# A change to a kernel

A Trainium2 kernel in raw Bass. Each change is traced through the code before it is run; then its result is given, and at the end why.

## The inputs

From the reference program:

~~~python
D_MODEL = 1024
BATCH = 1
SEQ = 512
DEPTH = 1
CHUNK = 64
Q_BLOCK = 128
ROPE_THETA = 500000.0
NORM_EPS = 1e-6
A_HEADS = 8
A_HEAD_DIM = 64
IDX_HEADS = 8
IDX_DIM = 64
TOPK_KEYS = 256
B_HEADS = 4
B_QK_DIM = 64
B_V_DIM = 2 * B_QK_DIM
ROT_DIM = A_HEAD_DIM // 4
N_EXPERTS = 32
TOP_EXPERTS = 4
D_EXPERT = 1024
SWIGLU_LIMIT = 7.0
SWIGLU_ALPHA = 1.702
MOE_BLOCK = 128
SPLITS = (A_HEADS * A_HEAD_DIM,
          A_HEAD_DIM,
          A_HEAD_DIM,
          IDX_HEADS * IDX_DIM,
          IDX_DIM,
          IDX_HEADS,
          B_HEADS * 2 * B_QK_DIM,
          B_HEADS * 2 * B_QK_DIM,
          B_HEADS * B_V_DIM)
D_IN = sum(SPLITS)
SPLIT_OFFSETS = np.cumsum(SPLITS)[:-1].tolist()
D_MIX = A_HEADS * A_HEAD_DIM + B_HEADS * B_V_DIM
kernel_name = 'hybrid_dsa_diffattn_moe_block'
_drawn_inputs = setup_inputs
def setup_inputs(seed: int = 0) -> dict:
    key = jax.random.key(seed)
    ks = jax.random.split(key, 24)
    f32 = jnp.float32
    L = DEPTH
    nrm = lambda k, shape, scale: jax.random.normal(k, shape, f32) * scale
    gain = lambda k, shape: 1.0 + 0.02 * jax.random.normal(k, shape, f32)
    x = jax.random.normal(ks[0], (BATCH, SEQ, D_MODEL), f32)
    offsets = jax.random.randint(ks[1], (BATCH, 1), 0, 4096) * CHUNK
    positions = (offsets + jnp.arange(SEQ)[None, :]).astype(jnp.int32)
    return {
        'x': x,
        'positions': positions,
        'g_attn': gain(ks[2], (L, D_MODEL)),
        'w_in': nrm(ks[3], (L, D_MODEL, D_IN), D_MODEL ** -0.5),
        'g_qa': gain(ks[4], (L, A_HEAD_DIM)),
        'g_ka': gain(ks[5], (L, A_HEAD_DIM)),
        'g_idx_k': gain(ks[6], (L, IDX_DIM)),
        'lambda_q1': nrm(ks[7], (L, B_QK_DIM), 0.1),
        'lambda_k1': nrm(ks[8], (L, B_QK_DIM), 0.1),
        'lambda_q2': nrm(ks[9], (L, B_QK_DIM), 0.1),
        'lambda_k2': nrm(ks[10], (L, B_QK_DIM), 0.1),
        'g_qb': gain(ks[11], (L, B_QK_DIM)),
        'g_kb': gain(ks[12], (L, B_QK_DIM)),
        'g_subln': gain(ks[13], (L, B_V_DIM)),
        'w_o': nrm(ks[14], (L, D_MIX, D_MODEL), D_MIX ** -0.5),
        'g_ffn': gain(ks[15], (L, D_MODEL)),
        'w_router': nrm(ks[16], (L, D_MODEL, N_EXPERTS), D_MODEL ** -0.5),
        'b_router': nrm(ks[17], (L, N_EXPERTS), 0.01),
        'w_gu': nrm(ks[18], (L, N_EXPERTS, D_MODEL, 2 * D_EXPERT), D_MODEL ** -0.5),
        'b_gu': nrm(ks[19], (L, N_EXPERTS, 2 * D_EXPERT), 0.02),
        'w_down': nrm(ks[20], (L, N_EXPERTS, D_EXPERT, D_MODEL), D_EXPERT ** -0.5),
        'b_down': nrm(ks[21], (L, N_EXPERTS, D_MODEL), 0.02),
    }
def setup_inputs(seed=0):
    import zlib
    import numpy as np
    out = dict(_drawn_inputs(seed))
    spreads = {}
    factors = {'g_qa': 4.275,
     'g_ka': 6.712,
     'lambda_k2': 12.84,
     'b_gu': 5.723,
     'b_down': 6.583,
     'b_router': 3.193,
     'g_kb': 2.79}
    for name, (base, spread) in spreads.items():
        noise = np.random.default_rng([zlib.crc32(name.encode()), seed]).standard_normal(out[name].shape)
        drawn = base * np.exp(spread * noise) if base else spread * noise
        out[name] = __import__('jax').numpy.asarray(drawn.astype(out[name].dtype))
    for name, factor in factors.items():
        out[name] = (out[name] * factor).astype(out[name].dtype)
    return out
~~~

## The kernel

This version passes the check below. Parts that the changes do not touch are left out, as marked.

~~~python
import math
from contextlib import ExitStack
import numpy as np
import concourse.bass as bass
from concourse import mybir
ALU = mybir.AluOpType
ACT = mybir.ActivationFunctionType
AX = mybir.AxisListType
F32 = mybir.dt.float32
F32R = mybir.dt.float32r
BF16 = mybir.dt.bfloat16
I32 = mybir.dt.int32
U32 = mybir.dt.uint32
P = 128
SEQ, D = 512, 1024
T = SEQ // P
KD = D // P
# ... lines 18 to 20 left out
HA, HI, HB, HD = 8, 8, 4, 64
# ... lines 22 to 24 left out
E, TOPE, DE = 32, 4, 1024
LIMIT, ALPHA = 7.0, 1.702
LAM_INIT = 0.8 - 0.6 * math.exp(0.0)
FAR = 2 ** 14
# ... lines 29 to 40 left out
WIDTH = [sum(n for _, n in c[1]) for c in CHUNKS] + [512, 512]
ITEMS = [(c, t) for c in range(len(CHUNKS)) for t in range(T) if not (CHUNKS[c][0] == "iq" and t == 0)]
# ... lines 43 to 131 left out
def number(kinds, count=lambda st: 1):
    at, out = 0, {}
    for st in PLAN:
        if st[0] in kinds:
# ... lines 136 to 146 left out
SCORE = number(("iscore", "score"))
PROD = number(("turn_p",))
HEADED = [u for u in range(len(ITEMS)) if has_heads(u)]
NORMED = [u for u in HEADED if CHUNKS[ITEMS[u][0]][0] != "iq"]
N_TOPK_SCORES = HI * (T - 1)
NG, ND = KD, KD // 2
NCH = NG + ND
# ... lines 154 to 159 stand in the diff
          w_gu, b_gu, w_down, b_down, out):
    with ExitStack() as ctx:
        at = {"free": 16512}
        def place(name, shape, dt, offset=None):
            size = int(np.prod(shape[1:])) * mybir.dt.size(dt)
            size = -(-size // 32) * 32
            if offset is None:
                offset = at["free"]
                at["free"] += size
            return nc.alloc_sbuf_tensor_at(name, shape, dt, offset=offset).ap()
        def sem(name):
            return ctx.enter_context(nc.semaphore(name))
        base = at["free"]
        W0 = place("W0", [P, 2, KD, 512], F32R)
        QA = place("QA", [P, HA, SEQ], F32R)
        W1 = place("W1", [P, 2, KD, 512], F32R)
        HT = place("HT", [P, 2, KD, SEQ], F32R)
        QB = place("QB", [P, 2 * HB, SEQ], F32R)
# ... lines 178 to 180 left out
        VB = place("VB", [P, T, 512], F32)
        VA = place("VA", [P, T, HD], F32)
        raw = place("raw", [P, 4, 512], F32)
        sq = place("sq", [P, 2, 512], F32)
        work = place("work", [P, T - 1, SEQ], F32)
        rel = place("rel", [P, 2, SEQ], F32)
        maskA = place("maskA", [P, T, SEQ], BF16)
        kept = at["free"]
        xs = place("xs", [P, T, D], F32, offset=base + 32768)
        squares = place("squares", [P, T, D], F32, offset=base + 49152)
        KB = W0
        IQ = QB
# ... lines 193 to 202 left out
        whl = place("whl", [P, HL, 2, 2048], F32R, offset=base + 49152)
# ... lines 204 to 211 stand in the diff
        xg1 = place("xg1", [P, D], F32, offset=o_qb + 45056)
        ysb = place("ysb", [P, D], F32, offset=o_qb + 50176)
        xg0 = place("xg0", [P, D], F32, offset=o_qb + 54272)
        xg = [xg0, xg1]
        oh = place("oh", [P, 2, T, P], BF16, offset=o_qb + 82944)
# ... lines 217 to 224 stand in the diff
        gden = place("gden", [P, T, E], F32, offset=o_qb + 62464)
        kef = place("kef", [P, T, E], F32, offset=o_qb + 62976)
        ident = place("ident", [P, P], F32)
# ... lines 228 to 260 left out
        iota = place("iota", [P, P], F32)
# ... lines 262 to 270 stand in the diff
        passed = place("passed", [P, 2 * E], U32)
# ... lines 272 to 278 stand in the diff
        GU, DN, TP = 0, 4, 6
# ... lines 280 to 288 left out
        dve_step = sem("dve_step")
# ... lines 290 to 311 left out
        score_ps = sem("score_ps")
# ... lines 313 to 328 left out
        x1_root = sem("x1_root")
# ... lines 330 to 335 left out
        picked = sem("picked")
# ... lines 337 to 342 stand in the diff
        chunk_hi = sem("chunk_hi")
        chunk_lo = sem("chunk_lo")
        chunk_used = sem("chunk_used")
        slots_ok = sem("slots_ok")
        pick_ok = sem("pick_ok")
        idx_ps = sem("idx_ps")
        idx_ok = sem("idx_ok")
        gates_ok = sem("gates_ok")
        gate_ps = sem("gate_ps")
# ... lines 352 to 359 stand in the diff
        xT_hi = sem("xT_hi")
# ... lines 361 to 369 left out
        yrow_ok = sem("yrow_ok")
        scattered = sem("scattered")
        round_step = sem("round_step")
        def rows_of(t):
            return slice(t * P, (t + 1) * P)
# ... lines 375 to 390 left out
        def split_w_lo(eng, m):
# ... lines 392 to 394 left out
            eng.tensor_tensor(b[:, 1], piece(m), b[:, 0].bitcast(F32), ALU.subtract).then_inc(w_lo, 1)
# ... lines 396 to 418 left out
        def wait_raw(eng, u):
            v = u - 4
            if v >= 0 and has_heads(v):
                eng.wait_ge(heads_lo, HEADED.index(v) + 1)
        def wait_stack(eng, u):
            k = HEADED.index(u)
            last = k - 1 if is_key(u) or (k and is_key(HEADED[k - 1])) else k - 2
# ... lines 426 to 428 left out
        def turned_heads(u, j):
            t = ITEMS[u][1]
            cols = rows_of(t)
# ... lines 432 to 438 left out
            dst = {"iq": IQ, "aq": QA, "bq": QB}[name]
# ... lines 440 to 465 left out
        def is0(r):
            return isinstance(r, int) and r == 0
        def after(eng, s, value):
            if not (isinstance(value, int) and value <= 0):
                eng.wait_ge(s, value)
# ... lines 471 to 474 left out
        def chunks():
            for i in range(E + 1):
                for c in range(NG if i < E else 0):
                    yield i, c
                for c in range(NG, NCH if i else NG):
# ... lines 480 to 482 left out
        def chunk_src(e, c):
            if c < NG:
                return w_gu[0, e, c * P:(c + 1) * P, :]
            return w_down[0, e].rearrange("(q j p) n -> q p j n", q=ND, j=2)[c - NG]
        def slot_ps(j):
# ... lines 488 to 493 stand in the diff
            after(eng, chunk_lo, PER_ROUND * r + n - RAW + 1)
            eng.dma_start(w if c < NG else w.rearrange("p (j n) -> p j n", j=2), chunk_src(e, c)) \
               .then_inc(landed[n % RAW], 16)
        def split_hi(act, r, e, c):
            n = chunk_no(e, c)
            act.wait_ge(landed[n % RAW], 16 * (PER_ROUND // RAW * r + n // RAW + 1))
            after(act, chunk_used, PER_ROUND * r + n - HL + 1)
            act.activation(whl[:, n % HL, 0, :], wraw[n % RAW], ACT.Copy).then_inc(chunk_hi, 1)
        def split_lo(eng, r, e, c):
            n = chunk_no(e, c)
            eng.wait_ge(chunk_hi, done(r, e, c))
            eng.tensor_tensor(whl[:, n % HL, 1, :], wraw[n % RAW], whl[:, n % HL, 0, :].bitcast(F32),
                              ALU.subtract).then_inc(chunk_lo, 1)
# ... lines 507 to 514 left out
        def _(sp):
            for t in range(T):
                sp.dma_start(xs[:, t, :], x[0, rows_of(t), :]).then_inc(x_in[t], 16)
            for m in range(4 * (WO + 2)):
# ... lines 519 to 528 left out
                if m == 3:
                    for dst, row in small:
                        sp.dma_start(dst, row, allow_slow_non_contiguous=True).then_inc(small_in, 16)
# ... lines 532 to 534 left out
            for t in range(T):
                if t >= 1:
                    sp.wait_ge(logit_ps, t)
                if t == T - 1:
                    sp.wait_ge(score_ps, SCORE["all"])
                    for h in range(2):
                        sp.dma_start(bg_raw[E * h:E * h + E, 0:2 * DE], b_gu[0]).then_inc(bg_in, 16)
                        sp.dma_start(bg_raw[E * h:E * h + E, 2 * DE:3 * DE], b_down[0]).then_inc(bg_in, 16)
                sp.dma_start(xres, x[0, rows_of(t), :]).then_inc(xres_in, 16)
# ... lines 544 to 547 left out
                sp.dma_start(out[0, rows_of(t), :], x1).then_inc(rows_out, 16)
                sp.wait_ge(h2_ok, t + 1)
                sp.dma_start(hd[rows_of(t), :], h2).then_inc(rows_out, 16)
# ... lines 551 to 559 left out
        def _(pool):
            steps = [0]
            def link(ins):
                steps[0] += 1
                ins.then_inc(pool_step, 1)
                pool.wait_ge(pool_step, steps[0])
            link(pool.memset(ident, 0.0))
            link(pool.affine_select(out=ident, in_=ident, compare_op=ALU.not_equal, fill=1.0, base=0,
                                    pattern=[[-1, P]], channel_multiplier=1))
            link(pool.tensor_copy(identb, ident))
# ... lines 570 to 575 left out
            link(pool.affine_select(out=tri, in_=ones, compare_op=ALU.is_gt, fill=0.0, base=0,
                                    pattern=[[1, P]], channel_multiplier=-1))
# ... lines 578 to 586 stand in the diff
            link(pool.affine_select(out=pick, in_=pick, compare_op=ALU.not_equal, fill=1.0, base=-E,
                                    pattern=[[-1, E + 1]], channel_multiplier=1))
# ... lines 589 to 591 left out
            for st in PLAN:
# ... lines 593 to 596 left out
                elif st[0] == "norm" and st[1] in NORMED:
                    u = st[1]
                    _, view = heads_of(u)
                    pool.wait_ge(scaled, NORMED.index(u) + 1)
                    pool.tensor_tensor(view, view, gain_of(u), ALU.mult).then_inc(gained, 1)
                elif st[0] == "sums" and st[1] in NORMED:
                    u = st[1]
                    n, _ = heads_of(u)
                    k = NORMED.index(u)
# ... lines 606 to 612 left out
                elif st[0] == "mix_norm":
                    pool.wait_ge(yroot, st[1] + 1)
                    link(pool.tensor_tensor(yB, yB, rstd[:, 4, 0:HB].unsqueeze(2)
# ... lines 616 to 621 stand in the diff
            pool.wait_ge(logit_ok, T)
            pool.memset(xg[0], 0.0).then_inc(xg_clear, 1)
# ... lines 624 to 628 left out
            def gather(r, j):
                pool.wait_ge(idx_ok, E * r + j + 1)
                after(pool, xT_ps, 2 * E * r + 2 * max(j - 1, 0))
                if not is0(r):
                    pool.tensor_tensor(passed[:, j:j + 1], zero, zero, ALU.add).then_inc(passed_ok, 1)
# ... lines 634 to 656 stand in the diff
        def _(act):
            act.dma_start(gcol, g_attn[0].rearrange("(k p) -> p k", p=P), allow_slow_non_contiguous=True) \
# ... lines 659 to 663 left out
            for st in PLAN:
# ... lines 665 to 687 left out
                elif kind == "proj":
# ... lines 689 to 692 left out
                    dst = raw[:, u % 4, 0:n] if has_heads(u) else VB[:, ITEMS[u][1], :]
# ... lines 694 to 697 left out
                elif kind == "split_heads":
# ... lines 699 to 707 left out
                    else:
                        act.activation(stk[:, k % 2, 0:n, 0:HD], view, ACT.Copy).then_inc(heads_hi, 1)
                elif kind == "turn_heads":
                    u = st[1]
                    if name_of(u) == "bq":
                        act.wait_ge(score_ps, N_TOPK_SCORES)
                    if name_of(u) == "bk":
                        act.wait_ge(projected, ITEM_NO[(WO - 2, T - 1)] + 1)
                    for j in range(turns_in(st)):
                        g = TURN[st] + j
                        act.wait_ge(turned, g + 1)
                        dst = turned_heads(u, j)[1]
# ... lines 720 to 722 left out
                        act.activation(dst, src, ACT.Copy).then_inc(turn_read[g % 2], 1)
                elif kind == "iscore":
                    v, w = SCORE[st], keys_of(st[1])
                    act.wait_ge(score_ps, v + 1)
# ... lines 727 to 774 left out
                elif kind == "turn_y":
                    t = st[1]
                    for j in range(2):
# ... lines 778 to 781 left out
                        act.activation(yT[:, 0, 4 * j:4 * j + 4, :],
                                       tbank(g).rearrange("p (k n) -> p k n", k=4), ACT.Copy) \
                           .then_inc(hi_ok, 1)
                elif kind == "setup":
                    act.wait_ge(angles, 1)
                    act.activation(sinr[:, :, HALF:ROT], ang, ACT.Sin).then_inc(sines, 1)
                    act.activation(cosr[:, :, 0:HALF], cyc, ACT.Sin).then_inc(sines, 1)
# ... lines 789 to 794 stand in the diff
                    act.wait_ge(acc_ps, T)
# ... lines 796 to 800 left out
                elif kind == "turn_h2":
# ... lines 802 to 807 left out
                    act.activation(h2T[:, 4 * j:4 * j + 4, :], tbank(g + j)
                                   .rearrange("p (k n) -> p k n", k=4), ACT.Copy).then_inc(turn_read[0], 1)
# ... lines 810 to 812 left out
            def slots(r, j):
                if is0(r) and j == 0:
# ... lines 815 to 817 left out
                after(act, gate_ps, E * r + j - 1 if j or not is0(r) else 0)
                after(act, slots_ok, E * r + j)
# ... lines 820 to 822 left out
                act.wait_ge(ohd_ok, E * r + j + 1)
# ... lines 824 to 833 stand in the diff
                    act.wait_ge(xT_ps, 2 * E * r + 2 * j + b + 1)
                    act.activation(xT[:, 0, 4 * b:4 * b + 4, :],
                                   ps[:, TP + b, :].rearrange("p (k n) -> p k n", k=4), ACT.Copy) \
                       .then_inc(xT_hi, 1)
            def turn_a_hi(r, e):
                after(act, chunk_used, PER_ROUND * r if e == 0 else done(r, e - 1, NCH - 1))
                for b in range(2):
                    act.wait_ge(aT_ps, 2 * E * r + 2 * e + b + 1)
                    act.activation(aT[:, 0, 4 * b:4 * b + 4, :],
                                   ps[:, TP + b, :].rearrange("p (k n) -> p k n", k=4), ACT.Copy) \
                       .then_inc(aT_hi, 1)
            def sigmoid(r, e):
                act.wait_ge(chunk_used, done(r, e, NG - 1))
                after(act, act_ok, E * r + e)
                act.activation(acts[:, 0, :].rearrange("p (a n) -> p a n", a=2), ps[:, GU:GU + 2, :], ACT.Sigmoid,
                               scale=ALPHA).then_inc(sig_ok, 1)
# ... lines 850 to 869 stand in the diff
                        pick_gu(r, 1)
                sigmoid(r, 0)
                turn_x_hi(r, 1)
                for i in range(1, E):
                    for c in range(NG):
# ... lines 875 to 880 left out
                            slots(r, i + 2)
# ... lines 882 to 889 stand in the diff
                    if i + 1 < E:
                        turn_x_hi(r, i + 1)
                    split_hi(act, r, i - 1, NCH - 1)
# ... lines 893 to 899 stand in the diff
            more_rounds(act, act_round)
        @block.vector
        def _(dve):
            steps = [0]
            def link(ins):
                steps[0] += 1
                ins.then_inc(dve_step, 1)
                dve.wait_ge(dve_step, steps[0])
            dve.wait_ge(x_sum, T)
            dve.tensor_scalar(ss[:, 4, 0:T], ss[:, 3, 0:T], 1.0 / D, EPS, ALU.mult, ALU.add).then_inc(x_mean, 1)
            for st in PLAN:
                kind = st[0]
                if kind == "turn_h":
                    k, g = st[1], TURN[st]
                    dve.wait_ge(hi_ok, SPLIT[st] + 1)
                    dve.scalar_tensor_tensor(out=HT[:, 1, k, :], in0=tbank(g), scalar=gcol[:, k:k + 1],
                                             in1=HT[:, 0, k, :].bitcast(F32), op0=ALU.mult,
                                             op1=ALU.subtract).then_inc(turn_read[g % 2], 1)
# ... lines 918 to 921 left out
                elif kind == "sums":
# ... lines 923 to 929 left out
                    if u in NORMED:
# ... lines 931 to 938 left out
                        dve.tensor_scalar(ss[:, k % 4, 0:n], ss[:, k % 4, 0:n], 1.0 / HD, EPS, ALU.mult,
                                          ALU.add).then_inc(summed, 1)
# ... lines 941 to 947 left out
                elif kind == "rope":
# ... lines 949 to 951 left out
                    if u in NORMED:
                        dve.wait_ge(gained, NORMED.index(u) + 1)
# ... lines 954 to 964 left out
                elif kind == "split_heads":
# ... lines 966 to 969 left out
                    if is_key(u):
                        for half_ in range(2):
                            cols = slice(half_ * HD, (half_ + 1) * HD)
# ... lines 973 to 979 left out
                elif kind == "iscore":
                    _, t, h = st
                    v, w = SCORE[st], keys_of(t)
                    dst = work[:, t - 1, 0:w]
# ... lines 984 to 1004 left out
                elif kind == "score":
                    n, v = st[1], SCORE[st]
                    t, j = n // 16, n % 16
                    dve.wait_ge(score_ps, v + 1)
# ... lines 1009 to 1024 left out
                elif kind == "mix_b":
# ... lines 1026 to 1028 left out
                    dve.tensor_scalar(ss[:, 4, 0:HB], ss[:, 4, 0:HB], 1.0 / (2 * HD), EPS, ALU.mult,
                                      ALU.add).then_inc(yss, 1)
# ... lines 1031 to 1046 left out
                elif kind == "setup":
# ... lines 1048 to 1052 left out
                    for scale in (2.0 ** 15, 1.0):
                        link(dve.tensor_scalar(cyc, ang, 1.0 / (2 * math.pi * scale), ROUND_BY, ALU.mult, ALU.add))
                        link(dve.tensor_scalar(cyc, cyc, ROUND_BY, None, ALU.subtract))
                        for part in TWO_PI:
                            link(dve.scalar_tensor_tensor(out=ang, in0=cyc, scalar=-part * scale, in1=ang,
                                                          op0=ALU.mult, op1=ALU.add))
                    link(dve.tensor_scalar(ang, ang, PI_BELOW, -PI_BELOW, ALU.min, ALU.max))
                    link(dve.scalar_tensor_tensor(out=cyc, in0=ang, scalar=-1.0, in1=ang, op0=ALU.mult, op1=ALU.max))
                    dve.tensor_scalar(cyc, cyc, -1.0, math.pi / 2, ALU.mult, ALU.add).then_inc(angles, 1)
                    link(dve.tensor_tensor(lamv[:, 0:2, :], lamv[:, 0:2, :], lamv[:, 2:4, :], ALU.mult))
                    dve.tensor_reduce(lams[:, 2:4], lamv[:, 0:2, :], AX.X, ALU.add).then_inc(lam_in, 1)
# ... lines 1064 to 1066 left out
                    link(dve.tensor_tensor(lams[:, 4:5], lams[:, 1:2], lams[:, 0:1], ALU.subtract))
                    link(dve.tensor_scalar(lams[:, 4:5], lams[:, 4:5], -LAM_INIT, None, ALU.add))
                    dve.wait_ge(sines, 2)
                    dve.tensor_scalar(sinr[:, :, 0:HALF], sinr[:, :, HALF:ROT], -1.0, None, ALU.mult)
# ... lines 1071 to 1077 stand in the diff
                                      ALU.subtract).then_inc(bg_ok, 1)
                elif kind == "post":
# ... lines 1080 to 1084 left out
                    dve.tensor_tensor(x1.rearrange("p (a n) -> p a n", a=2), ps[:, ACC:ACC + 2, :],
                                      xres.rearrange("p (a n) -> p a n", a=2), ALU.add).then_inc(x1_ok, 1)
# ... lines 1087 to 1091 left out
                elif kind == "post_norm":
                    t = st[1]
                    dve.wait_ge(x1_root, t + 1)
# ... lines 1095 to 1104 left out
                elif kind == "route":
# ... lines 1106 to 1109 left out
                    dve.tensor_tensor(lg[:, t, :], ps[:, ACC, 0:E], brt, ALU.add).then_inc(logit_ok, 1)
# ... lines 1111 to 1113 left out
            dve.tensor_tensor(gate, top8[:, :, 0:TOPE], top8[:, :, 0:1].to_broadcast([P, T, TOPE]),
                              ALU.subtract).then_inc(gates_in, 1)
# ... lines 1116 to 1124 left out
            link(dve.scalar_tensor_tensor(out=kef, in0=ps[:, TP + 1, 0:T * E].rearrange("p (t e) -> p t e", t=T),
                                          scalar=1.0, in1=selm, op0=ALU.add, op1=ALU.mult))
            link(dve.tensor_scalar(rank[:, :, 0:E], kef, -1.0, None, ALU.add))
            link(dve.tensor_reduce(cmax, ps[:, TP + 1, T * E:(T + 1) * E], AX.X, ALU.max))
            dve.tensor_copy(cnt, cmax).then_inc(routed, 1)
            def spread_gates():
                dve.wait_ge(gates_exp, 1)
                link(dve.tensor_reduce(gsum, gate, AX.X, ALU.add))
                link(dve.reciprocal(gsum, gsum))
                link(dve.tensor_tensor(gate, gate, gsum.unsqueeze(2).to_broadcast([P, T, TOPE]), ALU.mult))
                link(dve.tensor_tensor(onek.rearrange("p t k e -> p (t k) e"),
                                       one.rearrange("p t k e -> p (t k) e"),
# ... lines 1137 to 1142 stand in the diff
                        ins.then_inc(gates_ok, 1)
                    else:
# ... lines 1145 to 1156 stand in the diff
                    dve.wait_ge(xT_hi, 2 * E * r + 2 * j + b + 1)
                    dve.tensor_tensor(xT[:, 1, 4 * b:4 * b + 4, :],
# ... lines 1159 to 1164 stand in the diff
                    dve.tensor_tensor(aT[:, 1, 4 * b:4 * b + 4, :],
                                      ps[:, TP + b, :].rearrange("p (k n) -> p k n", k=4),
                                      aT[:, 0, 4 * b:4 * b + 4, :].bitcast(F32), ALU.subtract) \
                       .then_inc(aT_lo, 1)
            def lin(r, e):
                dve.wait_ge(chunk_used, done(r, e, NG - 1))
                dve.tensor_scalar(acts[:, 1, :].rearrange("p (a n) -> p a n", a=2), ps[:, GU + 2:GU + 4, :],
                                  LIMIT + 1.0, 1.0 - LIMIT, ALU.min, ALU.max).then_inc(lin_ok, 1)
            def activate(r, e):
# ... lines 1174 to 1178 left out
                after(dve, aT_ps, 2 * E * r + 2 * e)
                dve.scalar_tensor_tensor(out=acts[:, 2, :].rearrange("p (a n) -> p a n", a=2),
                                         in0=ps[:, GU:GU + 2, :], scalar=LIMIT,
                                         in1=acts[:, 1, :].rearrange("p (a n) -> p a n", a=2),
                                         op0=ALU.min, op1=ALU.mult).then_inc(act_ok, 1)
# ... lines 1184 to 1190 stand in the diff
                if is0(r):
# ... lines 1192 to 1194 left out
                if is0(r):
                    dve.wait_ge(chunk_lo, 2)
                    split_lo(dve, 0, 0, 2)
# ... lines 1198 to 1203 stand in the diff
                turn_x_lo(r, 1)
                activate(r, 0)
                for i in range(1, E):
                    for c in range(NG):
# ... lines 1208 to 1210 left out
                    for c in range(NG, NCH - 1):
                        split_lo(dve, r, i - 1, c)
                        if c == NG + 1 and i + 2 < E:
# ... lines 1214 to 1226 left out
        def _(pe):
# ... lines 1228 to 1239 left out
            for st in PLAN:
# ... lines 1241 to 1243 left out
                elif kind == "proj":
# ... lines 1245 to 1250 left out
                    dst = ps[:, ACC + u % 2, 0:WIDTH[c]]
# ... lines 1252 to 1257 left out
                elif kind == "turn_heads":
                    u = st[1]
                    pe.wait_ge(heads_lo, HEADED.index(u) + 1)
                    for j in range(turns_in(st)):
                        turn(TURN[st] + j, [s_.bitcast(F32) for s_ in turned_heads(u, j)[0]])
                elif kind == "iscore":
# ... lines 1264 to 1269 left out
                    dst = ps[:, S_BANK + v % 2, 0:w]
                    pe.matmul(dst, IQ[:, h, rows_of(t)], KAI[:, 0, 0, 0:w], start=True, stop=False)
                    pe.matmul(dst, IQ[:, h, rows_of(t)], KAI[:, 0, 1, 0:w], start=False, stop=True) \
                      .then_inc(score_ps, 1)
                elif kind == "score":
# ... lines 1275 to 1280 left out
                    dst = ps[:, S_BANK + v % 2, 0:w]
# ... lines 1282 to 1292 left out
                    pe.matmul(dst, q, keys[1], start=False, stop=True).then_inc(score_ps, 1)
# ... lines 1294 to 1300 left out
                elif kind == "values":
# ... lines 1302 to 1309 left out
                    for b in range(t + 1):
                        if which == "B":
                            dst, val = ps[:, OB, h * P:(h + 1) * P], VB[:, b, h * P:(h + 1) * P]
                        else:
                            dst, val = ps[:, OA, h * HD:(h + 1) * HD], VA[:, b, :]
# ... lines 1315 to 1347 left out
            for t in range(T):
                dst = ps[:, TP + 1, t * E:(t + 1) * E]
                for b in range(t):
                    pe.matmul(dst, ones, selb[:, b, :], start=(b == 0), stop=False)
                pe.matmul(dst, tri, selb[:, t, :], start=(t == 0), stop=True)
            for b in range(T):
                ins = pe.matmul(ps[:, TP + 1, T * E:(T + 1) * E], ones, selb[:, b, :], start=(b == 0),
                                stop=(b == T - 1))
            ins.then_inc(rank_ps, 1)
            def find(r, j):
# ... lines 1358 to 1372 stand in the diff
                pe.wait_ge(gslot_ok, E * r + min(j + 2, E))
                after(pe, aT_lo, 2 * E * r + 2 * max(j - 1, 0))
                pe.wait_ge(gathered[j % 2], 16 * (E // 2 * r + j // 2 + 1))
                for b in range(2):
                    for k in range(4):
                        ins = pe.transpose(ps[:, TP + b, k * P:(k + 1) * P],
                                           xg[j % 2][:, (4 * b + k) * P:(4 * b + k + 1) * P], ident)
                    ins.then_inc(xT_ps, 1)
            def turn_a(r, e):
                pe.wait_ge(act_ok, E * r + e + 1)
                for b in range(2):
                    for k in range(4):
# ... lines 1385 to 1390 stand in the diff
                w = whl[:, chunk_no(e, c) % HL].rearrange("p s (j n) -> p s j n", j=nj)
                last = c in (NG - 1, NCH - 1)
                for j in range(nj):
# ... lines 1394 to 1400 stand in the diff
                pe.wait_ge(pick_ok, E * r + i + 1)
                after(pe, act_ok, E * r + i)
                for q, bank in enumerate(banks):
                    ins = pe.matmul(bank, sel_gu, bgs[:, 512 * q:512 * q + 512], start=True, stop=False)
                ins.then_inc(bias_mm, 1)
                pe.wait_ge(xT_lo, 2 * E * r + 2 * i + 2)
                for c in range(NG):
# ... lines 1408 to 1425 stand in the diff
                    chunk_products(r, e, c, [[aT[:, a, k + j, :] for j in range(2)] for a in range(2)], banks)
            def pe_round(r):
                if is0(r):
# ... lines 1429 to 1432 left out
                find(r, 0)
                find(r, 1)
                find_gates(r, 0)
                find_gates(r, 1)
                if is0(r):
# ... lines 1438 to 1469 left out
~~~

## The check

Each version is built for the chip and then run in the instruction-level simulator with its race detector on. The run must end, and the outputs must be finite and agree with the reference within bounds. A version can fail by a data race, a semaphore race, a deadlock, NaN or inf, wrong values, a read of memory that it has not written, or a refusal by the build. The simulator fills memory that was never written with NaN and refuses most reads of bytes that still belong to an earlier tile.

## Change 1, to the kernel above

~~~diff
--- before.py
+++ after.py
@@ -154,6 +154,7 @@
 PER_ROUND = NCH * E
 RAW, HL = 8, 4
 SIG_TOP = 1.0 / (1.0 + math.exp(-ALPHA * LIMIT))
+DENSE_AT = [(0, 3), (0, 5), (1, 1), (1, 3)]
 ROUNDS = SEQ // P
 def build(nc, x, positions, g_attn, w_in, g_qa, g_ka, g_idx_k, lambda_q1, lambda_k1,
           lambda_q2, lambda_k2, g_qb, g_kb, g_subln, w_o, g_ffn, w_router, b_router,
@@ -204,8 +205,8 @@
         o_qb = base + 49152 + 65536
         wraw = [place(f"wraw{s}", [P, 2048], F32, offset=base + 8192 * s if s < 6 else o_qb + 66560 + 8192 * (s - 6))
                 for s in range(RAW)]
-        bgs = place("bgs", [2 * E, 3072], F32R, offset=o_qb)
-        bg_raw = place("bg_raw", [2 * E, 3072], F32, offset=o_qb + 12288)
+        bgs = place("bgs", [P, 3072], F32R, offset=o_qb)
+        bg_raw = place("bg_raw", [P, 3072], F32, offset=o_qb + 12288)
         aT = place("aT", [P, 2, KD, P], F32R, offset=o_qb + 16384)
         xT = place("xT", [P, 2, KD, P], F32R, offset=o_qb + 24576)
         acts = place("acts", [P, 3, 1024], F32, offset=o_qb + 32768)
@@ -217,8 +218,9 @@
         rank = place("rank", [P, T, E + 1], F32, offset=o_qb + 63488)
         selm = place("selm", [P, T, E], F32, offset=o_qb + 64032)
         selb = place("selb", [P, T, E], BF16, offset=o_qb + 64544)
-        sel_gu = place("sel_gu", [2 * E, P], F32R, offset=o_qb + 64800)
-        sel_dn = place("sel_dn", [2 * E, P], F32R, offset=o_qb + 65312)
+        sel_gu = place("sel_gu", [P, P], F32R, offset=o_qb + 64800)
+        gdup = place("gdup", [P, T, 2, E], F32, offset=o_qb + 49152)
+        gT = place("gT", [2 * E, 2, T * P], F32R, offset=o_qb + 12288)
         at["free"] = kept
         one = place("one", [P, T, TOPE, E], F32, offset=o_qb + 58368)
         onek = place("onek", [P, T, TOPE, E], F32, offset=o_qb + 60416)
@@ -262,9 +264,7 @@
         tri = place("tri", [P, P], BF16)
         ones = place("ones", [P, P], BF16)
         tokf = place("tokf", [P, 1], F32)
-        tok1 = place("tok1", [P, T], BF16)
-        tokg = place("tokg", [P, T, E + 1, 3], BF16)
-        tok128 = place("tok128", [P, T], BF16)
+        tokg = place("tokg", [P, T, E + 1, 5], BF16)
         idx = place("idx", [P, E], U32)
         gslot = place("gslot", [P, E + 1], F32)
         zero = place("zero", [P, 1], U32)
@@ -272,7 +272,7 @@
         ohd = place("ohd", [P, T, P], BF16)
         cmax = place("cmax", [P, 1], F32)
         cnt = place("cnt", [P, 1], I32)
-        pick = place("pick", [2 * E, E + 1], F32)
+        pick = place("pick", [P, E + 1], F32)
         assert at["free"] <= nc.sbuf_usable_end, at["free"]
         ps = ctx.enter_context(nc.psum_tensor("ps", [P, 8, 512], F32))
         S_BANK, TP_BANK, ACC, OB, OA = 0, 2, 4, 6, 7
@@ -337,6 +337,7 @@
         rank_ps = sem("rank_ps")
         routed = sem("routed")
         bg_in = sem("bg_in")
+        bg_zero = sem("bg_zero")
         bg_hi = sem("bg_hi")
         bg_ok = sem("bg_ok")
         landed = [sem(f"landed{s}") for s in range(RAW)]
@@ -352,8 +353,11 @@
         gslot_ok = sem("gslot_ok")
         ohd_ok = sem("ohd_ok")
         passed_ok = sem("passed_ok")
-        sel_ok = sem("sel_ok")
-        down_bias_mm = sem("down_bias_mm")
+        gdup_ok = sem("gdup_ok")
+        gT_ps = sem("gT_ps")
+        gT_hi = sem("gT_hi")
+        gT_lo = sem("gT_lo")
+        dense_ps = sem("dense_ps")
         xg_clear = sem("xg_clear")
         gathered = [sem("gathered0"), sem("gathered1")]
         xT_ps = sem("xT_ps")
@@ -488,6 +492,7 @@
             return ps[:, GU if j == 1 else TP + 1, 0:1]
         def gates_ps(j):
             return ps[:, GU + 1 if j == 1 else TP, 0:3]
+        found_ps = ps[:, TP, 0:5]
         def load_chunk(eng, r, e, c):
             n = chunk_no(e, c)
             w = wraw[n % RAW]
@@ -578,9 +583,9 @@
             link(pool.iota(tokf, pattern=[[0, 1]], base=0, channel_multiplier=1,
                            allow_small_or_imprecise_dtypes=True))
             link(pool.memset(tokg, 0.0))
-            link(pool.tensor_copy(tok1, tokf.to_broadcast([P, T])))
+            link(pool.tensor_copy(tokg[:, :, :, 3], tokf.unsqueeze(2).to_broadcast([P, T, E + 1])))
             for t in range(T):
-                link(pool.memset(tok128[:, t:t + 1], float(P * t - FAR)))
+                link(pool.memset(tokg[:, t, :, 4], float(P * t - FAR)))
             link(pool.memset(pick, 0.0))
             link(pool.affine_select(out=pick, in_=pick, compare_op=ALU.not_equal, fill=1.0, base=0,
                                     pattern=[[-1, E + 1]], channel_multiplier=1))
@@ -616,6 +621,11 @@
                                             .to_broadcast([P, HB, 2 * HD]), ALU.mult))
                     pool.tensor_tensor(yB, yB, gsub.unsqueeze(1).to_broadcast([P, HB, 2 * HD]), ALU.mult) \
                         .then_inc(yb_ok, 1)
+                elif st[0] == "biases":
+                    pool.wait_ge(score_ps, SCORE["all"])
+                    pool.wait_ge(x1_root, T - 1)
+                    pool.memset(bg_raw[2 * E:P, :], 0.0).then_inc(bg_zero, 1)
+                    pool.wait_ge(bg_zero, 1)
                 elif st[0] == "post_mean":
                     pool.wait_ge(x1_mean, st[1] + 1)
                     pool.tensor_tensor(tss[:, 2:3], tss[:, 1:2], half[:, 0:1], ALU.pow).then_inc(x1_root, 1)
@@ -634,23 +644,32 @@
                 pool.indirect_dma_start(xg[j % 2], None, hd, bass.IndirectOffsetOnAxis(ap=idx[:, j:j + 1], axis=0),
                                         bounds_check=SEQ - 1, oob_is_err=False).then_inc(gathered[j % 2], 16)
             def scatter(r, e):
-                pool.wait_ge(yrow_ok, E * r + e + 1)
-                after(pool, scattered, 16 * (E * r + e))
+                pool.wait_ge(yrow_ok, T + E * r + e + 1)
+                pool.wait_ge(scattered, 16 * (T + E * r + e))
                 if not is0(r):
                     pool.tensor_tensor(passed[:, E + e:E + e + 1], zero, zero, ALU.add).then_inc(passed_ok, 1)
                 pool.indirect_dma_start(out[0], bass.IndirectOffsetOnAxis(ap=idx[:, e:e + 1], axis=0),
                                         ysb, None, bounds_check=SEQ - 1, oob_is_err=False,
                                         compute_op=ALU.add).then_inc(scattered, 16)
+            def add_dense(t):
+                pool.wait_ge(yrow_ok, t + 1)
+                after(pool, scattered, 16 * t)
+                pool.dma_start(out[0, rows_of(t), :], ysb, accum_op=ALU.add).then_inc(scattered, 16)
             def pool_round(r):
                 gather(r, 0)
                 gather(r, 1)
                 for i in range(E + 2):
+                    if is0(r) and i == 0:
+                        add_dense(0)
+                    if is0(r) and i == 1:
+                        for t in range(1, T):
+                            add_dense(t)
                     if i >= 2:
                         scatter(r, i - 2)
                     if i + 2 < E:
                         gather(r, i + 2)
                 after(pool, passed_ok, 2 * E * r)
-                pool.wait_ge(scattered, 16 * (E * r + E))
+                pool.wait_ge(scattered, 16 * (T + E * r + E))
             pool_round(0)
             more_rounds(pool, pool_round)
         @block.scalar
@@ -789,6 +808,7 @@
                     act.wait_ge(lam_in, 1)
                     act.activation(lams[:, 0:2], lams[:, 2:4], ACT.Exp).then_inc(lam_exp, 1)
                 elif kind == "biases":
+                    act.wait_ge(bg_zero, 1)
                     act.wait_ge(bg_ok, 1)
                     act.activation(bgs, bg_raw, ACT.Copy).then_inc(bg_hi, 1)
                 elif kind == "post_norm" and st[1] == T - 1:
@@ -824,10 +844,15 @@
                 act.activation(oh[:, j % 2], ohd, ACT.Relu, bias=1.0, scale=-1.0).then_inc(slots_ok, 1)
             def pick_gu(r, e):
                 after(act, bias_mm, E * r + e)
-                act.activation(sel_gu, pick[:, e:e + 1].to_broadcast([2 * E, P]), ACT.Copy).then_inc(pick_ok, 1)
-            def pick_dn(r, e):
-                after(act, down_bias_mm, E * r + e)
-                act.activation(sel_dn, pick[:, e:e + 1].to_broadcast([2 * E, P]), ACT.Copy).then_inc(sel_ok, 1)
+                act.activation(sel_gu, pick[:, e:e + 1].to_broadcast([P, P]), ACT.Copy).then_inc(pick_ok, 1)
+            def turn_g_hi():
+                act.wait_ge(gT_ps, 1)
+                act.activation(gT[:, 0, :], ps[0:2 * E, TP, :], ACT.Copy).then_inc(gT_hi, 1)
+            def dense_rows(t):
+                act.wait_ge(dense_ps, t + 1)
+                after(act, scattered, 16 * t)
+                act.activation(ysb.rearrange("p (a n) -> p a n", a=2), ps[:, DN:DN + 2, :], ACT.Copy) \
+                   .then_inc(yrow_ok, 1)
             def turn_x_hi(r, j):
                 after(act, chunk_used, PER_ROUND * r if j == 0 else done(r, j - 1, NG - 1))
                 for b in range(2):
@@ -850,20 +875,23 @@
             def y_rows(r, e):
                 act.wait_ge(chunk_used, done(r, e, NCH - 1))
                 act.wait_ge(gslot_ok, E * r + e + 1)
-                after(act, scattered, 16 * (E * r + e))
+                act.wait_ge(scattered, 16 * (T + E * r + e))
                 act.activation(ysb.rearrange("p (a n) -> p a n", a=2), ps[:, DN:DN + 2, :], ACT.Copy,
                                scale=gslot[:, e:e + 1]).then_inc(yrow_ok, 1)
             def act_round(r):
                 slots(r, 0)
                 slots(r, 1)
                 pick_gu(r, 0)
-                pick_dn(r, 0)
                 if is0(r):
                     split_hi(act, 0, 0, 2)
                     split_hi(act, 0, 0, 3)
                 turn_x_hi(r, 0)
                 for c in range(HL if is0(r) else 0, NG):
                     split_hi(act, r, 0, c)
+                    if is0(r) and c == 4:
+                        turn_g_hi()
+                    if is0(r) and c == 7:
+                        dense_rows(0)
                     if c == 5:
                         slots(r, 2)
                     if c == 6:
@@ -882,8 +910,8 @@
                         if c == 6:
                             if i + 1 < E:
                                 pick_gu(r, i + 1)
-                            if i >= 2:
-                                pick_dn(r, i - 1)
+                        if is0(r) and i == 1 and c in (1, 5, 7):
+                            dense_rows((1, 5, 7).index(c) + 1)
                     for c in range(NG, NCH - 1):
                         split_hi(act, r, i - 1, c)
                     sigmoid(r, i)
@@ -893,7 +921,6 @@
                 for c in range(NG, NCH):
                     split_hi(act, r, E - 1, c)
                 y_rows(r, E - 2)
-                pick_dn(r, E - 1)
                 turn_a_hi(r, E - 1)
                 y_rows(r, E - 1)
             act_round(0)
@@ -1071,7 +1098,7 @@
                     link(dve.tensor_copy(cosr[:, :, HALF:ROT], cosr[:, :, 0:HALF]))
                 elif kind == "biases":
                     dve.wait_ge(bg_in, 64)
-                    dve.tensor_scalar(bg_raw[:, DE:2 * DE], bg_raw[:, DE:2 * DE], 1.0, None, ALU.add) \
+                    dve.tensor_scalar(bg_raw[0:2 * E, DE:2 * DE], bg_raw[0:2 * E, DE:2 * DE], 1.0, None, ALU.add) \
                        .then_inc(bg_ok, 1)
                     dve.wait_ge(bg_hi, 1)
                     dve.tensor_tensor(bgs[E:2 * E, :], bg_raw[E:2 * E, :], bgs[E:2 * E, :].bitcast(F32),
@@ -1137,6 +1164,8 @@
                                        gate.rearrange("p t k -> p (t k)").unsqueeze(2)
                                        .to_broadcast([P, T * TOPE, E]), ALU.mult))
                 link(dve.tensor_reduce(gden, onek.rearrange("p t k e -> p t e k"), AX.X, ALU.add))
+                dve.tensor_copy(gdup, gden.unsqueeze(2).to_broadcast([P, T, 2, E])).then_inc(gdup_ok, 1)
+                dve.wait_ge(gdup_ok, 1)
                 for n in range(3):
                     ins = dve.tensor_copy(tokg[:, :, 0:E, n], gden)
                     if n == 2:
@@ -1145,12 +1174,17 @@
                         link(ins)
                         link(dve.tensor_tensor(gden, gden, tokg[:, :, 0:E, n], ALU.subtract))
             def slot_rows(r, j):
-                dve.wait_ge(idx_ps, E * r + j + 1)
-                dve.tensor_scalar(idx[:, j:j + 1], slot_ps(j), float(FAR), None, ALU.add) \
-                   .then_inc(idx_ok, 1)
+                if j < 2:
+                    dve.wait_ge(idx_ps, 2 * r + j + 1)
+                    dve.tensor_scalar(idx[:, j:j + 1], slot_ps(j), float(FAR), None, ALU.add) \
+                       .then_inc(idx_ok, 1)
+                else:
+                    dve.wait_ge(gate_ps, E * r + j + 1)
+                    dve.tensor_scalar(idx[:, j:j + 1], found_ps[:, 3:4], found_ps[:, 4:5], float(FAR), ALU.add, ALU.add) \
+                       .then_inc(idx_ok, 1)
             def slot_gates(r, j):
                 dve.wait_ge(gate_ps, E * r + j + 1)
-                dve.tensor_reduce(gslot[:, j:j + 1], gates_ps(j), AX.X, ALU.add) \
+                dve.tensor_reduce(gslot[:, j:j + 1], gates_ps(j) if j < 2 else found_ps[:, 0:3], AX.X, ALU.add) \
                    .then_inc(gslot_ok, 1)
             def turn_x_lo(r, j):
                 for b in range(2):
@@ -1159,6 +1193,10 @@
                                       ps[:, TP + b, :].rearrange("p (k n) -> p k n", k=4),
                                       xT[:, 0, 4 * b:4 * b + 4, :].bitcast(F32), ALU.subtract) \
                        .then_inc(xT_lo, 1)
+            def turn_g_lo():
+                dve.wait_ge(gT_hi, 1)
+                dve.tensor_tensor(gT[:, 1, :], ps[0:2 * E, TP, :], gT[:, 0, :].bitcast(F32),
+                                  ALU.subtract).then_inc(gT_lo, 1)
             def turn_a_lo(r, e):
                 for b in range(2):
                     dve.wait_ge(aT_hi, 2 * E * r + 2 * e + b + 1)
@@ -1184,7 +1222,7 @@
             def dve_round(r):
                 if not is0(r):
                     dve.wait_ge(gate_ps, E * r)
-                    dve.wait_ge(scattered, 16 * E * r)
+                    dve.wait_ge(scattered, 16 * (T + E * r))
                     dve.tensor_scalar(iota, iota, float(P), None, ALU.add).then_inc(round_step, 1)
                 slot_rows(r, 0)
                 slot_rows(r, 1)
@@ -1198,6 +1236,8 @@
                 turn_x_lo(r, 0)
                 for c in range(3 if is0(r) else 0, NG):
                     split_lo(dve, r, 0, c)
+                    if is0(r) and c == 4:
+                        turn_g_lo()
                 slot_rows(r, 2)
                 slot_gates(r, 2)
                 lin(r, 0)
@@ -1358,15 +1398,21 @@
                 pe.wait_ge(slots_ok, E * r + j + 1)
                 dst = slot_ps(j)
                 for t in range(T):
-                    pe.matmul(dst, oh[:, j % 2, t, :], tok1[:, t:t + 1], start=(t == 0), stop=False)
-                    ins = pe.matmul(dst, oh[:, j % 2, t, :], tok128[:, t:t + 1], start=False,
+                    pe.matmul(dst, oh[:, j % 2, t, :], tokg[:, t, j, 3:4], start=(t == 0), stop=False)
+                    ins = pe.matmul(dst, oh[:, j % 2, t, :], tokg[:, t, j, 4:5], start=False,
                                     stop=(t == T - 1))
                 ins.then_inc(idx_ps, 1)
             def find_gates(r, j):
                 if is0(r) and j == 0:
                     pe.wait_ge(gates_ok, 1)
                 for t in range(T):
-                    ins = pe.matmul(gates_ps(j), oh[:, j % 2, t, :], tokg[:, t, j, :],
+                    ins = pe.matmul(gates_ps(j), oh[:, j % 2, t, :], tokg[:, t, j, 0:3],
+                                    start=(t == 0), stop=(t == T - 1))
+                ins.then_inc(gate_ps, 1)
+            def find_both(r, j):
+                pe.wait_ge(slots_ok, E * r + j + 1)
+                for t in range(T):
+                    ins = pe.matmul(found_ps, oh[:, j % 2, t, :], tokg[:, t, j, :],
                                     start=(t == 0), stop=(t == T - 1))
                 ins.then_inc(gate_ps, 1)
             def turn_x(r, j):
@@ -1385,6 +1431,20 @@
                         ins = pe.transpose(ps[:, TP + b, k * P:(k + 1) * P],
                                            acts[:, 2, (4 * b + k) * P:(4 * b + k + 1) * P], ident)
                     ins.then_inc(aT_ps, 1)
+            def turn_g():
+                pe.wait_ge(gdup_ok, 1)
+                for t in range(T):
+                    ins = pe.transpose(ps[0:2 * E, TP, rows_of(t)], gdup[:, t].rearrange("p a e -> p (a e)"), ident)
+                ins.then_inc(gT_ps, 1)
+            def dense_bias(t):
+                pe.wait_ge(gT_lo, 1)
+                after(pe, yrow_ok, t)
+                for q in range(2):
+                    cols = slice(2 * DE + 512 * q, 2 * DE + 512 * q + 512)
+                    for a in range(2):
+                        ins = pe.matmul(ps[:, DN + q, :], gT[:, a, rows_of(t)], bgs[0:2 * E, cols],
+                                        start=(a == 0), stop=(a == 1))
+                ins.then_inc(dense_ps, 1)
             def chunk_products(r, e, c, a, banks):
                 pe.wait_ge(chunk_lo, done(r, e, c))
                 nj = len(a[0])
@@ -1394,7 +1454,8 @@
                     for n, (x_, b) in enumerate(((0, 0), (0, 1), (1, 0))):
                         for q, bank in enumerate(banks):
                             ins = pe.matmul(bank, a[x_][j], w[:, b, j, 512 * q:512 * q + 512],
-                                            start=False, stop=last and j == nj - 1 and n == 2)
+                                            start=c == NG and j == 0 and n == 0,
+                                            stop=last and j == nj - 1 and n == 2)
                 ins.then_inc(chunk_used, 1)
             def gate_up(r, i):
                 banks = [ps[:, GU + q, :] for q in range(4)]
@@ -1408,18 +1469,16 @@
                     chunk_products(r, i, c, [[xT[:, a, c, :]] for a in range(2)], banks)
                     if c == 0 and i:
                         turn_a(r, i - 1)
+                    if is0(r) and i == 0 and c == 0:
+                        turn_g()
+                    if is0(r) and (i, c) in DENSE_AT:
+                        dense_bias(DENSE_AT.index((i, c)))
                     if c == 5 and i + 2 < E:
                         after(pe, aT_lo, 2 * E * r + 2 * i)
-                        find(r, i + 2)
-                        find_gates(r, i + 2)
+                        find_both(r, i + 2)
             def down(r, e):
                 banks = [ps[:, DN + q, :] for q in range(2)]
-                pe.wait_ge(sel_ok, E * r + e + 1)
-                after(pe, yrow_ok, E * r + e)
-                for q, bank in enumerate(banks):
-                    ins = pe.matmul(bank, sel_dn, bgs[:, 2 * DE + 512 * q:2 * DE + 512 * q + 512],
-                                    start=True, stop=False)
-                ins.then_inc(down_bias_mm, 1)
+                pe.wait_ge(yrow_ok, T + E * r + e)
                 pe.wait_ge(aT_lo, 2 * E * r + 2 * e + 2)
                 for c in range(NG, NCH):
                     k = 2 * (c - NG)
~~~

### Trace

**Step 1. The hunks.**
- `DENSE_AT` gives four (expert, chunk) points.
- `bgs`, `bg_raw` and `pick` widen to 128 partitions, and `sel_dn` goes.
- `sel_gu` widens likewise. `gdup` (1024 B) goes at o_qb+49152 and `gT` (4096 B) at o_qb+12288.
- `tok1` and `tok128` fold into `tokg[..., 3]` and `[..., 4]`.
- Semaphores `bg_zero`, `gdup_ok`, `gT_ps`, `gT_hi`, `gT_lo`, `dense_ps` arrive; `sel_ok` and `down_bias_mm` leave.
- `found_ps` is bank TP, columns 0:5.
- Pool: `tokg` fills, a `biases` memset, `add_dense`, and scatter counts shifted by T.
- ACT: `turn_g_hi`, `dense_rows`, and no `pick_dn`.
- DVE: `gdup`, `turn_g_lo`, and a new `slot_rows` for j >= 2.
- PE: `find_both`, `turn_g`, `dense_bias`. `down` starts its banks with the first product.

**Step 2. Bytes.** `bgs` fills o_qb+0..12288 and `bg_raw` 12288..24576, with the same columns as before. `gT` takes 12288..16384, under `aT` at 16384. `acts` ends at 45056, `xg1` at 49152, `gdup` at 50176, where `ysb` starts. Nothing shown overlaps a live tensor. `tokg` goes from 800 to 1344 padded bytes and two 32-byte tensors go, so the net is +480. The total cannot be formed, since lines 228 to 260 are left out.

**Step 3. Rows 64..127 of the biases.** Could the memset run too early or block Pool? It waits `score_ps` at `SCORE["all"]`, as SP's bias loads do, so the last reads of `QB` by scores are over. It also waits `x1_root` >= 3, which Pool itself increments in `post_mean`. ACT and DVE at `biases` already depend on `bg_in`, which SP issues after `logit_ps` >= 3. Hence tile 2's post work must precede `biases` in a PLAN that passes, and Pool has met three `post_mean` entries. PLAN itself is not printed. ACT waits `bg_zero` and `bg_ok` before copying all 128 rows, so no unwritten row is read.

**Step 4. `pick` over 128 rows.** The selects put 1 at p = j and p = 32 + j. Columns 0..31 reach p = 63 at most; only the unused column 32 has p = 64. Rows 64..127 of `sel_gu` are zero against zero rows of `bgs`. The gate-up bias value is unchanged.

**Step 5. `tokg`.** Could PE's reads of columns 3 and 4 clash with DVE's writes of columns 0..2? The element addresses differ: stride 10 bytes, offsets 0, 2, 4 against 6, 8. The call of `spread_gates` is in a left-out line; the printed code shows `slot_rows(0)` and `(1)` waiting `idx_ps` 1 and 2 just before an `if is0(r)` block. The values P*t - FAR are -16384, -16256, -16128, -16000, all multiples of 128 with short mantissas, exact in bf16. An empty slot gives 0 + 0 + 16384, beyond `bounds_check`.

**Step 6. `slot_rows` for j >= 2.** The input is PSUM column 3 and the pointer scalar PSUM column 4. The Trainium skill's PSUM page limits a VectorE instruction to one PSUM tensor input and says pointer scalars do not count, so this is legal. `idx_ps` now rises twice a round, and the waits say 2r + j + 1. `gate_ps` still rises once per j, so `slots` and the round waits hold.

**Step 7. Bank TP, first trip.** `gate_up(0,0)` waits `xT_lo` >= 2, so TP is read out before `turn_g` writes four [64,128] blocks, each from a [128,64] operand. ACT reads after `gT_ps`, DVE after `gT_hi`. `find_both(0,2)` at c = 5 rewrites TP, after `dense_bias(0)` at c = 3 waited for `gT_lo`. Later, `find_both(i+2)` follows `aT_lo` >= 2i. DVE's two reads for slot 2 are rows then gates, and `turn_x(1)` waits `gslot_ok` >= 3. For middle trips the DVE call order is left out.

**Step 8. Can PE at (0,3) hang on `gT_lo`?** ACT reaches `turn_g_hi` after `split_hi` of n = 4, which needs `chunk_used` >= 1. DVE's `turn_g_lo` follows `split_lo(4)`. PE has used chunks 0..3 and issued `turn_g`. Progress is assured.

**Step 9. The remaining dense steps.**
- (0,5): PE waits `yrow_ok` 1. ACT's `dense_rows(0)` follows split n = 7, needing `chunk_used` 4, already met. In between, `slots(0,2)` needs `gate_ps` 1 and `pick_gu(0,1)` needs `bias_mm` 1, both met.
- (1,1): `yrow_ok` 2 comes from `dense_rows(1)` after n = 9, which needs `chunk_used` 6, and `scattered` 16.
- (1,3): `yrow_ok` 3 comes after n = 13, which needs `chunk_used` 10, and PE has 12. It also needs `scattered` 32.
- `dense_rows(3)` follows n = 15, `chunk_used` 12, `dense_ps` 4, `scattered` 48.

Does Pool hold this up? It issues `add_dense(0)`, then `gather(0,2)`, whose `idx_ok` 3 follows `find_both(0,2)` at PE's (0,5). That lies behind `dense_bias(1)`, which needs only `yrow_ok` 1, not Pool. Then come adds 1..3, then `gather(3)`. `turn_x(2)` needs gather 2 only, already issued. No cycle.

**Step 10. Banks DN and `ysb`.** Each `dense_bias(t)` waits `yrow_ok` t, so ACT has read the previous tile. `down(0,0)` waits `yrow_ok` 4. The first `y_rows` waits `scattered` 64, and `scatter(0,0)` waits `yrow_ok` 5 and `scattered` 64. Every accumulate into `out` waits for the full count of the one before, which the DMA page demands of accumulates on the same bytes. SP's first write of `out` must be complete too; its wait lies in lines 624 to 628, left out. The gathers of `hd` lean on the same place.

**Step 11. `start` in `down`.** It is true for c = 8, j = 0, n = 0 on each of the two banks, once each; for c < 8 it is false, and gate-up keeps its bias matmul as opener. In a later round `down` waits T + E*r + e, and T stays constant since dense runs only in round 0.

**Step 12. Values.** Formerly each row got gate * (product + bias). Now the product is scaled by `gslot`, and dense adds the sum over experts of gate * b_down. `gdup` repeats gates over rows 0..31 (high bias) and 32..63 (low bias), and `gT` high plus low covers the gate. `gden` is copied before the subtraction loop destroys it, held by `dve.wait_ge(gdup_ok, 1)`. Unselected experts have gate 0.

**Step 13. `gT` over `bg_raw`.** DVE last reads `bg_raw` rows 32..63 in `biases`; `gT_hi` is written after `gT_ps`, after `gdup_ok`, a later DVE step. `gdup` lies on bytes of an earlier phase whose tenants are partly left out; its write follows routing.

**Step 14. Weighing.** No fault is found. The riskiest new access is the rewrite of TP by `find_both(0,2)`, closed by `pe.wait_ge(gT_lo, 1)` in `dense_bias(0)`. Residual risk sits in unprinted offsets, the space total and the unseen wait for `out`. The forecast is a pass.

Verdict before the run: it passes the check (chance of passing: 84 in 100).

### Result

The version passed the check. It also gave the right result on a Trainium2 chip.

## Why change 1 passed

A near version failed with a data race:

~~~text
RaceCondition: Single-core race (core 0)
WRITE(gdup_88) without proper synchronization with prior op WRITE(wraw6_73) that updates landed6 to 16, but this WRITE only waited on landed6 >= 0. The prior op is SDMA packets on HWDGE queue of SP (qSPDynamicHW) engines 0,1,2,3,4,5,6,7,8,9,10,11,12,13,14,15 (#76 on engine 0).
Prior Instruction I-262 :  SP DMACopy out=[dt.float32@wraw6_73_set:[[2048, 128], [1, 2048]]] in=[dt.float32@in_w_gu_dram_set+1572864:[[2048, 128], [1, 2048]]] queue=qSPDynamicHW mode=Copy oob_is_err=True cce_op=AluOpType.bypass single_packet=False ant_dge_precooked=True  update:S[landed6]+=16
[cut]
~~~

From that version to this one:

~~~diff
--- before.py
+++ after.py
@@ -155,5 +155,5 @@
 RAW, HL = 8, 4
 SIG_TOP = 1.0 / (1.0 + math.exp(-ALPHA * LIMIT))
-DENSE_AT = [(0, 3), (0, 5), (0, 7), (1, 1)]
+DENSE_AT = [(0, 3), (0, 5), (1, 1), (1, 3)]
 ROUNDS = SEQ // P
 def build(nc, x, positions, g_attn, w_in, g_qa, g_ka, g_idx_k, lambda_q1, lambda_k1,
@@ -184,5 +184,4 @@
         raw = place("raw", [P, 4, 512], F32)
         sq = place("sq", [P, 2, 512], F32)
-        o_work = at["free"]
         work = place("work", [P, T - 1, SEQ], F32)
         rel = place("rel", [P, 2, SEQ], F32)
@@ -221,6 +220,6 @@
         selb = place("selb", [P, T, E], BF16, offset=o_qb + 64544)
         sel_gu = place("sel_gu", [P, P], F32R, offset=o_qb + 64800)
-        gdup = place("gdup", [P, T, 2, E], F32, offset=o_work)
-        gT = place("gT", [2 * E, 2, T * P], F32R, offset=o_work + 1024)
+        gdup = place("gdup", [P, T, 2, E], F32, offset=o_qb + 49152)
+        gT = place("gT", [2 * E, 2, T * P], F32R, offset=o_qb + 12288)
         at["free"] = kept
         one = place("one", [P, T, TOPE, E], F32, offset=o_qb + 58368)
@@ -912,6 +911,6 @@
                             if i + 1 < E:
                                 pick_gu(r, i + 1)
-                        if is0(r) and i == 1 and c in (1, 3, 5):
-                            dense_rows((c + 1) // 2)
+                        if is0(r) and i == 1 and c in (1, 5, 7):
+                            dense_rows((1, 5, 7).index(c) + 1)
                     for c in range(NG, NCH - 1):
                         split_hi(act, r, i - 1, c)
~~~

The easiest place to break was where the new scratch tensors lie, because SP streams weight chunks into `wraw` ahead of routing. `gdup` sits at `offset=o_qb + 49152` and takes 1024 bytes, filling the gap between `xg1`, which ends at 49152, and `ysb`, which starts at 50176. `gT` sits at `offset=o_qb + 12288`, takes 4096 bytes and ends where `aT` starts. `wraw6` starts at o_qb+66560 and `wraw` 0 to 5 end at base+49152, while o_qb is base+114688, so no chunk load touches either tensor.

The near version put `gdup` at `offset=o_work`. Its message names the pair: SP's DMA into `wraw6`, and a write of `gdup` that "only waited on landed6 >= 0". The source offset 1572864 is 6 × 128 × 2048, which is gate-up chunk 6 of expert 0. The exact value of `o_work` depends on left-out lines, but the message shows the overlap. DVE's `dve.tensor_copy(gdup, ...)` has no `landed[6]` wait beside it in either version, so in this one disjoint bytes protect it. The rule, from the message, is that a write over a DMA's destination must be ordered after that DMA's completion. `gT` reuses `bg_raw` only after the chain `gdup_ok`, `gT_ps`, which follows DVE's bias step.

The trace in hindsight. The forecast was right. Step 2 decided it: it placed `gdup` between `xg1` and `ysb`, and `gT` below `aT`. It did not name the `wraw` prefetch, the one writer that the near version met. Steps 8 to 10 hold on recount: `chunk_used` 1, 4, 6, 10 and 12, `scattered` 16, 32, 48 and 64. Step 3 inferred the order of `post_mean` and `biases` from an unprinted PLAN. Steps 2, 5, 7, 10 and 13 leaned on left-out lines for the space total, the call of `spread_gates`, the later DVE order, the first write of `out`, and the earlier tenants. The pass settles these for the checker, and one correct chip run agrees.

To carry over. When new scratch is laid over reused SBUF by hand-set offsets, compare its byte range with every prefetch buffer whose DMA may be in flight at its first write, and check for a wait on that DMA wherever they overlap.
